# A change to a kernel

A Trainium2 kernel in raw Bass. Each change is traced through the code before it is run; then its result is given, and at the end why.

## The inputs

From the reference program:

~~~python
D_MODEL = 1024
BATCH = 1
SEQ = 256
DEPTH = 2
DEC_BATCH = 8
DEC_SEQ = 8
PAST_LEN = 256
PAGE_SIZE = 128
N_MIXERS = 2
N_ATTN_LAYERS = (DEPTH + 1) // 2
N_RET_LAYERS = DEPTH // 2
ATTN_HEADS = 16
ATTN_HEAD_DIM = 64
ATTN_WIDTH = ATTN_HEADS * ATTN_HEAD_DIM
IDX_HEADS = 8
IDX_DIM = 64
IDX_TOPK_MAX = 256
Q_BLOCK = 128
ROPE_THETA = 10000.0
ATTN_IN = 3 * ATTN_WIDTH + IDX_HEADS * IDX_DIM + IDX_DIM + IDX_HEADS
RET_HEADS = 4
RET_QK_DIM = D_MODEL // RET_HEADS
RET_V_DIM = 2 * D_MODEL // RET_HEADS
RET_CHUNK = 128
RET_IN = 2 * RET_HEADS * RET_QK_DIM + 2 * RET_HEADS * RET_V_DIM
N_EXPERTS = 16
N_GROUPS = 4
EXPERTS_PER_GROUP = N_EXPERTS // N_GROUPS
TOPK_EXPERTS = 2
EXPERT_DIM = D_MODEL // 2
DEEPNORM_ALPHA = (2 * DEPTH) ** 0.25
DEEPNORM_BETA = (8 * DEPTH) ** -0.25
LN_EPS = 1e-5
kernel_name = "hybrid_dsa_retention_moe_step"
F32 = jnp.float32
_drawn_inputs = setup_inputs
def setup_inputs(seed: int = 0) -> dict:
    key = jax.random.key(seed)
    ks = jax.random.split(key, 24)
    n_pages = PAST_LEN // PAGE_SIZE
    used = DEC_BATCH * n_pages
    pool = used + used // 4
    def nrm(k, shape, scale):
        return jax.random.normal(k, shape, F32) * scale
    return {
        'x_prompt': nrm(ks[0], (BATCH, SEQ, D_MODEL), 1.0),
        'x_sample': nrm(ks[1], (DEC_BATCH, DEC_SEQ, D_MODEL), 1.0),
        'cache_k': nrm(ks[2], (N_ATTN_LAYERS, pool, PAGE_SIZE, ATTN_HEADS, ATTN_HEAD_DIM), 1.0),
        'cache_v': nrm(ks[3], (N_ATTN_LAYERS, pool, PAGE_SIZE, ATTN_HEADS, ATTN_HEAD_DIM), 1.0),
        'cache_idx_k': nrm(ks[4], (N_ATTN_LAYERS, pool, PAGE_SIZE, IDX_DIM), 1.0),
        'state_ret': nrm(ks[5], (N_RET_LAYERS, DEC_BATCH, RET_HEADS, RET_QK_DIM, RET_V_DIM), 0.3),
        'page_table': jax.random.permutation(ks[6], pool)[:used].reshape(DEC_BATCH, n_pages).astype(jnp.int32),
        'w_in_attn': nrm(ks[7], (N_ATTN_LAYERS, D_MODEL, ATTN_IN), D_MODEL ** -0.5),
        'w_out_attn': nrm(ks[8], (N_ATTN_LAYERS, ATTN_WIDTH, D_MODEL), ATTN_WIDTH ** -0.5 * DEEPNORM_BETA),
        'w_in_ret': nrm(ks[9], (N_RET_LAYERS, D_MODEL, RET_IN), D_MODEL ** -0.5),
        'ret_norm_gain': 1.0 + nrm(ks[10], (N_RET_LAYERS, RET_HEADS * RET_V_DIM), 0.02),
        'w_out_ret': nrm(ks[11], (N_RET_LAYERS, RET_HEADS * RET_V_DIM, D_MODEL), (RET_HEADS * RET_V_DIM) ** -0.5 * DEEPNORM_BETA),
        'w_router': nrm(ks[12], (D_MODEL, N_EXPERTS), D_MODEL ** -0.5),
        'b_router': nrm(ks[13], (N_EXPERTS,), 0.01),
        'w_exp_gate': nrm(ks[14], (DEPTH, N_EXPERTS, D_MODEL, EXPERT_DIM), D_MODEL ** -0.5),
        'w_exp_up': nrm(ks[15], (DEPTH, N_EXPERTS, D_MODEL, EXPERT_DIM), D_MODEL ** -0.5),
        'w_exp_down': nrm(ks[16], (DEPTH, N_EXPERTS, EXPERT_DIM, D_MODEL), EXPERT_DIM ** -0.5 * DEEPNORM_BETA),
        'ln_gain': 1.0 + nrm(ks[17], (DEPTH, 2, D_MODEL), 0.02),
        'ln_bias': nrm(ks[18], (DEPTH, 2, D_MODEL), 0.02),
    }
def setup_inputs(seed=0):
    import zlib
    import numpy as np
    out = dict(_drawn_inputs(seed))
    spreads = {}
    factors = {'ret_norm_gain': 5.353}
    for name, (base, spread) in spreads.items():
        noise = np.random.default_rng([zlib.crc32(name.encode()), seed]).standard_normal(out[name].shape)
        drawn = base * np.exp(spread * noise) if base else spread * noise
        out[name] = __import__('jax').numpy.asarray(drawn.astype(out[name].dtype))
    for name, factor in factors.items():
        out[name] = (out[name] * factor).astype(out[name].dtype)
    return out
~~~

## The kernel

This version passes the check below. Parts that the changes do not touch are left out, as marked.

~~~python
from contextlib import ExitStack
import numpy as np
import concourse.bass as bass
from concourse import mybir
ALU = mybir.AluOpType
ACT = mybir.ActivationFunctionType
AX = mybir.AxisListType.X
F32 = mybir.dt.float32
F32R = mybir.dt.float32r
I32 = mybir.dt.int32
D = 1024
KC = D // 128
PROMPT, NSEQ, DSEQ = 256, 8, 8
SAMPLE = NSEQ * DSEQ
TOK = PROMPT + SAMPLE
ROWS = [128, 128, 64]
PAST, PAGE = 256, 128
HEADS, HD = 16, 64
# ... lines 19 to 21 left out
RH, RQ, RV = 4, 256, 512
NE, NGRP, EPG, ED = 16, 4, 4, 512
# ... lines 24 to 26 left out
BIG = 2.0 ** 120
TAKEN = -(2.0 ** 125)
W_KW = ID + IH
NRING, SLOT = 6, 4096
# ... lines 31 to 38 stand in the diff
    def load(key, s):
        place[key], before[key], held[s] = s, held.get(s), key
    def rounded(key, s):
        high[key], high_before[key], held[s] = s, held.get(s), key
    for n, u in enumerate(IN_ORDER):
# ... lines 44 to 51 left out
    for s, where in enumerate((1, 2, 0, 5, 4, 3, 1, 2)):
        load(("cache", s), where)
    load(("out", 0), 0)
    load(("out", 1), 5)
    for j in range(6):
        load(("moe0", j), j)
        held[j] = ("moe0", 3 * NE - 6 * (1 + (j < 2)) + j)
# ... lines 59 to 71 stand in the diff
        load(("moe1", j), j)
    return place, before, high, high_before
PLACE, BEFORE, HIGH, HIGH_BEFORE = plan_slots()
PARTED = [("in", u) for u in IN_ORDER] + [("rin", n) for n in range(12)] + [("rout", n) for n in range(4)]
WIDE = 256 + 2 * SAMPLE
LOW_X = KC * WIDE
# ... lines 78 to 87 left out
def last_product(unit):
    kind, u = unit
    if kind in ("moe0", "moe1"):
        p, what = u // 6, u % 6 // 2
# ... lines 92 to 97 stand in the diff
        use[key] = (bank, count[bank])
        count[bank] += 1
    def turn(name):
        for t in range(3):
# ... lines 102 to 174 left out
    moe(0)
    turn("x2")
    for n in range(8):
        for t in range(3):
# ... lines 179 to 203 stand in the diff
    turn("x3")
    moe(1)
    return use
USE = psum_uses()
# ... lines 208 to 214 stand in the diff
    pos = np.concatenate([np.arange(PROMPT), PAST + np.arange(SAMPLE) % DSEQ, np.zeros(64, int)])
    pos = pos.reshape(3, 128)
    def rope(d):
        inv = f(10000.0) ** (-np.arange(0, d, 2, dtype=f) / f(d))
        ang = pos.astype(f)[:, :, None] * inv[None, None, :]
        t = np.stack([np.cos(ang), np.sin(ang)], 2)
# ... lines 221 to 223 left out
    c = {"ident": np.eye(128), "tri": (i[:, None] < i[None, :]), "iota": np.tile(np.arange(TOK), (128, 1)),
         "first16": np.tile(NE - np.arange(NE), (128, 1)), "first4": np.tile(NGRP - np.arange(NGRP), (128, 1)),
# ... lines 226 to 248 left out
    inseq = (t64[None, :] // DSEQ == t64[:, None] // DSEQ)[:, None, :]
    sd[:64] = np.where((d8 >= 0) & inseq, np.exp(d8 * lg[None, :, None]) * ks, 0)
    c["sdecay"] = sd.reshape(128, -1)
    qd = np.exp((np.arange(DSEQ) + 1)[None, None, :] * lg[:, None, None]).repeat(2, 1)
    c["qdecay"] = np.tile(qd.reshape(1, -1), (128, 1))
# ... lines 254 to 260 stand in the diff
def nth(key, p):
    if isinstance(p, int):
        return USE[key(p)]
    (b, n1), (_, n2) = USE[key(1)], USE[key(2)]
    assert all(USE[key(i)] == (b, n1 + (i - 1) * (n2 - n1)) for i in range(1, NE // 2 - 1))
# ... lines 266 to 269 left out
    (b, n1), (_, n2) = USE[key(1)], USE[key(2)]
    assert all(USE[key(i)] == (b, n1 + (i - 1) * (n2 - n1)) for i in range(1, NE // 4))
    return b, g * (n2 - n1) + (2 * n1 - n2)
def columns(view, names):
    out, at = {}, 0
# ... lines 275 to 280 left out
        self.eng, self.sem, self.n = eng, sem, 0
# ... lines 282 to 285 left out
def build(nc, A, O):
    with ExitStack() as ctx:
        def sb(name, width, dt=F32, rows=128):
            return ctx.enter_context(nc.sbuf_tensor(name, [rows, width], dt))
        def sem(name):
            return ctx.enter_context(nc.semaphore(name))
        as_parts = {}
        def sb_with_parts(name, width):
            at = -(-nc.sbuf_base // 32) * 32
# ... lines 295 to 306 left out
        epst = sb("epst", 1)
# ... lines 308 to 311 left out
        ARENA = 22030
        narrow = nc.alloc_sbuf_tensor_at("narrow_parts", [128, KC * W_KW], F32R, offset=-(-nc.sbuf_base // 32) * 32)
        arena = sb_with_parts("arena", ARENA)
        bank = [ctx.enter_context(nc.psum_tensor(f"bank{b}", [128, 512], F32)) for b in range(8)]
# ... lines 316 to 325 left out
        at = [0]
# ... lines 327 to 351 left out
        at[0] = here + 3072
# ... lines 353 to 389 left out
        RC = columns(part(sum(RET_C.values()), 0), RET_C)
        at[0] = max(at[0], 2 * D)
        v = part(3 * RH * RV).rearrange("p (t h n) -> p t h n", t=3, h=RH)
        kt_flat = part(3 * D)
        kt = kt_flat.rearrange("p (t h d) -> p t h d", t=3, h=RH)
# ... lines 395 to 399 left out
        rst = part(3 * 20).rearrange("p (t j) -> p t j", t=3)
        innS = part(RH * 64).rearrange("p (h i) -> p h i", h=RH)
        at_kd = at[0]
        kd = part(D).rearrange("p (h d) -> p h d", h=RH)
        st_out = part(1024).rearrange("p (b n) -> p b n", b=2)
        here = at[0]
# ... lines 406 to 411 stand in the diff
        QM = part(RH * 2 * NSEQ * 32, here).rearrange("p (x s t) -> p x s t", x=RH * 2, s=NSEQ)
        bank_full = [sem(f"bank_full{b}") for b in range(8)]
        bank_free = [sem(f"bank_free{b}") for b in range(8)]
        landed = [sem(f"landed{i}") for i in range(NRING)]
        state_stored = [sem(f"state_stored{s}") for s in range(NSEQ)]
        dve_step, act_step = sem("dve_step"), sem("act_step")
        x_in, com_in, attn_c_in, ret_c_in = sem("x_in"), sem("com_in"), sem("attn_c_in"), sem("ret_c_in")
        router_in, gain_in, pages_in = sem("router_in"), sem("gain_in"), sem("pages_in")
        ln_in = [sem(f"ln_in{j}") for j in range(4)]
        ik_in = sem("ik_in")
        bro_in = sem("bro_in")
        zeroed = sem("zeroed")
        e_used, re_used = sem("e_used"), sem("re_used")
        r_ready, rk_ready = sem("r_ready"), sem("rk_ready")
        tile_stored = [sem(f"tile_stored{t}") for t in range(3)]
        v_stored, y_stored = sem("v_stored"), sem("y_stored")
        relu_used, qib_ready, bias_ready = sem("relu_used"), sem("qib_ready"), sem("bias_ready")
        qb_ready, new_kt = sem("qb_ready"), sem("new_kt")
        max_s, exp_s, p_s, o2_s = sem("max_s"), sem("exp_s"), sem("p_s"), sem("o2_s")
        max_ready, exp_ready, p_ready = sem("max_ready"), sem("exp_ready"), sem("p_ready")
        var_ready, std_ready, x_ready, y_begun = sem("var_ready"), sem("std_ready"), sem("x_ready"), sem("y_begun")
        logit_max, logit_exp, chosen_ready, most_ready = (sem("logit_max"), sem("logit_exp"), sem("chosen_ready"),
                                                          sem("most_ready"))
        oh_ready, g_ready = sem("oh_ready"), sem("g_ready")
        x_rounded, x_rest = sem("x_rounded"), sem("x_rest")
        over = [{e: sem(f"over_{e}{L}") for e in ("gate", "up", "down", "pe", "act", "dve")} for L in range(2)]
# ... lines 438 to 443 stand in the diff
        extra_landed = [sem("extra_landed0"), sem("extra_landed1")]
        ys_high, oht_ready = sem("ys_high"), sem("oht_ready")
        half_ready, silu_ready = sem("half_ready"), sem("silu_ready")
        NIN = len(IN_ORDER)
        block = ctx.enter_context(nc.Block())
        NPAIR = NE // 2
        def wait_full(eng, *key):
            b, n = USE[key]
            eng.wait_ge(bank_full[b], n + 1)
            return bank[b]
        def wait_emptied(eng, *key):
            b, n = USE[key]
            eng.wait_ge(bank_free[b], n + 1)
        def freed(key):
            return bank_free[USE[key][0]]
# ... lines 459 to 477 left out
        def weights(key):
            at = LOW_X if key == ("in", 7) else 0
            return slot(PLACE[key])[:, at:at + KC * width_of(key)].rearrange("p (k n) -> p k n", k=KC)
        def rounded(key):
            if key == ("in", 7):
                return narrow[:, :].rearrange("p (k n) -> p k n", k=KC)
            return single(slot(HIGH[key]).rearrange("p (k n) -> p k n", k=KC))
        def wait_landed(eng, key):
            eng.wait_ge(landed[PLACE[key]], LANDED[key])
        def wait_let_go(eng, key):
            if key and key[0] == "state":
                eng.wait_ge(state_stored[key[1]], 16)
            elif key and key[0] == "rout" and key[1] % 2 == 0:
# ... lines 491 to 496 stand in the diff
                return cols, roT[:, 4 * n:4 * n + 4, cols]
            return slice(320, 384), rlow[n][:, :, 256:320]
        def high_part(act, d):
            key = PARTED[d]
            wait_landed(act, key)
            wait_let_go(act, HIGH_BEFORE[key])
            for k in ([slice(0, 4), slice(4, 8)] if d == 0 else [slice(0, 8)]):
                act.activation(rounded(key)[:, k], weights(key)[:, k], ACT.Copy).then_inc(high_ready, 1)
        def low_part(dve, d):
            key = PARTED[d]
            dve.wait_ge(high_ready, d + 2)
            dve.tensor_tensor(single(weights(key)), weights(key), rounded(key), ALU.subtract).then_inc(low_ready, 1)
# ... lines 509 to 519 left out
        def expert_load(sp, L, j, p, parity=0):
# ... lines 521 to 551 left out
        def overflow_loads(sp, L):
# ... lines 553 to 558 left out
            wait_full(sp, "gate", L, NPAIR - 1)
# ... lines 560 to 562 left out
        def _(sp):
            sp.dma_start(pages[0:1, :], A["page_table"].rearrange("s g -> (s g)").rearrange("(o s) -> o s", o=1)).then_inc(pages_in, 16)
            for t in range(3):
                sp.dma_start(X[0:ROWS[t], t, :], token_rows(A["x_p"], A["x_s"], t)).then_inc(x_in, 16)
            for kind, u in STREAM:
# ... lines 568 to 574 stand in the diff
                        if L == 0:
                            overflow_loads(sp, L)
                    continue
                wait_let_go(sp, BEFORE[kind, u])
                where = PLACE[kind, u]
# ... lines 580 to 591 left out
        def _(pool):
# ... lines 593 to 612 left out
            for n in (4, 5):
                for t in range(3):
                    pool.wait_ge(r_ready, 3 * n + t + 1)
                    pool.dma_start(token_rows(O["k_p"], O["k_s"], t)[:, (n - 4) * 512:(n - 3) * 512],
                                   R[0:ROWS[t], t, :]).then_inc(tile_stored[t], 16)
            for t in range(3):
                wait_emptied(pool, "in", 7, t)
                pool.dma_start(token_rows(O["v_p"], O["v_s"], t), V[0:ROWS[t], t, :]).then_inc(v_stored, 16)
# ... lines 621 to 623 left out
            pool.wait_ge(v_stored, 3 * 16)
            pool.wait_ge(x_ready, 3)
            ln_load(1)
# ... lines 627 to 641 stand in the diff
            for t in range(3):
                pool.wait_ge(x_ready, 9 + t + 1)
                pool.dma_start(token_rows(O["y_p"], O["y_s"], t), X[0:ROWS[t], t, :]).then_inc(y_stored, 16)
            for t in range(3):
                pool.wait_ge(tile_stored[t], 3 * 16)
            for b in range(2):
                pool.wait_ge(sto_stored[b], RH * 16)
# ... lines 649 to 651 left out
        def wait_expert_landed(eng, L, j, p, parity, half):
# ... lines 653 to 661 left out
        def experts_pe(pe, L, fill, full):
# ... lines 663 to 693 left out
            def scatter(q, key_p, tiles=range(6)):
                for j in tiles:
# ... lines 696 to 699 left out
                    to, half = single(OHT[:, t * 128:t * 128 + r]), slice(h * 512, (h + 1) * 512)
# ... lines 701 to 811 left out
        def _(pe):
            def fill(key):
                b, n = USE[key]
                if n:
                    pe.wait_ge(bank_free[b], n)
                return bank[b]
            def full(key):
                return bank_full[USE[key][0]]
# ... lines 820 to 848 left out
            def project(ps, t, x, w, width=512, start=True, stop=True, halfway=None, of=(0, 1)):
                r = ROWS[t]
                for k in range(KC):
                    if k == KC // 2 and halfway:
                        halfway()
                    if len(w) == 1:
                        pairs = [(0, 0)]
                    else:
                        pairs = [(0, 0), (0, 1), (1, 0)] if t < 2 else [(1, 0), (1, 1)]
                        pairs = [(a, c) for a, c in pairs if c in of]
                    for i, (a, c) in enumerate(pairs):
                        at = dict(start=(start and k == i == 0), stop=(stop and k == KC - 1 and i == len(pairs) - 1))
                        if t < 2 or len(w) == 2:
                            last = pe.matmul(ps[:, 0:width], x(t, a, k), w[c][:, k, 0:width], **at)
                        else:
                            for j in range(2):
                                last = pe.matmul(ps[64 * j:64 * j + 64, 0:256], x(t, a, k), w[c][:, k, 256 * j:256 * j + 256], **at)
                return last
            def parts(key):
                return [rounded(key), single(weights(key))]
            def x_parts(t, part, k):
# ... lines 870 to 957 left out
            for n in range(16):
# ... lines 959 to 968 left out
                for j in range(2):
                    head = 2 * (2 * cc + j) + par
# ... lines 971 to 979 left out
            for s in range(NSEQ + 1):
# ... lines 981 to 998 left out
                if s < NSEQ:
# ... lines 1000 to 1005 left out
                    for i in range(2):
                        for g in range(4):
                            c, own = 2 * g + i, slice(32 * g, 32 * g + 32)
# ... lines 1009 to 1059 left out
            for t in range(3):
                for n in range(4):
                    wait_emptied(pe, "rturn", n, t)
                for n in range(4, 8):
                    wait_emptied(pe, "rin", n, t)
            ps = fill(("sinner",))
            for h in range(RH):
                for c in range(2):
# ... lines 1068 to 1078 stand in the diff
                wait_landed(pe, ("state", s))
                st = weights(("state", s))
                for c in range(2):
                    for h in range(RH):
                        last = pe.matmul(so[g][32 * h:32 * h + 32, :], QM[:, 2 * h + c, s, :], st[:, 2 * h + c, :],
# ... lines 1084 to 1096 stand in the diff
                for c in range(2):
                    last = pe.matmul(ps[:, 256:384], rkT[:, 2 * h + c, 128:256], rqT[:, 2 * h + c, 128:256], start=(c == 0), stop=(c == 1))
                last.then_inc(full(("inner", h)), 1)
                if h == 0:
                    pe.wait_ge(kd_ready, 1)
                for c in range(2):
                    ps = fill(("rstate", h, c))
                    for t in range(2):
                        last = pe.matmul(ps[:, :], kt[:, t, h, c * 128:(c + 1) * 128], v[:, t, h, :], start=(t == 0), stop=(t == 1))
                    last.then_inc(full(("rstate", h, c)), 1)
                wait_emptied(pe, "inner", h)
                ps = fill(("ro", h, 0))
                pe.matmul(ps[:, :], inn[:, 0:128], v[:, 0, h, :], start=True, stop=True).then_inc(full(("ro", h, 0)), 1)
# ... lines 1110 to 1128 stand in the diff
                    if u == 0 and kh == 1:
                        for t in range(3):
                            turn_o(3, t)
                    pe.wait_ge(low_ready, NIN + 12 + 2 * u + kh)
# ... lines 1133 to 1204 left out
        def _(act):
            step = Chain(act, act_step)
            def copy(out, in_):
                return act.activation(out, in_, ACT.Copy)
# ... lines 1209 to 1219 left out
            def staged(key, t, out, func=ACT.Copy, width=512):
                ps = wait_full(act, *key)
                if t < 2:
                    act.activation(out[:, 0:width], ps[:, 0:width], func).then_inc(freed(key), 1)
                    return
                copy(out[0:64, 0:width], ps[0:64, 0:width]).then_inc(half_ready, 1)
                if func != ACT.Copy:
                    wait_emptied(act, *key)
                    act.activation(out[0:64, 0:width], out[0:64, 0:width], func).then_inc(silu_ready, 1)
# ... lines 1229 to 1287 left out
            for n in range(16 + 2):
# ... lines 1289 to 1293 left out
                if n < 16:
# ... lines 1295 to 1297 left out
                    for j in range(2):
                        last = act.activation(P[:, n % 3, j * nk:(j + 1) * nk], P[:, n % 3, j * nk:(j + 1) * nk], ACT.Exp,
                                              bias=small[:, c + 2 + j:c + 3 + j], scale=HD ** -0.5, accum_out=small[:, c + 4 + j:c + 5 + j])
# ... lines 1301 to 1307 left out
            for s in range(NSEQ + 1):
# ... lines 1309 to 1315 left out
                if s:
# ... lines 1317 to 1319 left out
                    copy(PT[0:64, b % 2, 256:384], ps[0:64, 256:384]).then_inc(freed(("pturn_s", b)), 1)
                if s < NSEQ:
# ... lines 1322 to 1324 left out
                    act.activation(P[:, s % 2, 0:KEYS], ps[:, 0:KEYS], ACT.Exp, bias=small[:, c + 1:c + 2], scale=HD ** -0.5,
                                   accum_out=small[:, c + 2:c + 3]).then_inc(freed(("sattn", s)), 1)
            norm_act(act, 0)
            turned("x1")
            experts_act(act, 0)
# ... lines 1330 to 1338 stand in the diff
                        if k >= 2:
                            act.wait_ge(re_used, k - 1)
                        staged(("rin", n, t), t, RE[:, k % 2, :])
                    else:
                        staged(("rin", n, t), t, v[:, t, n - 4, :])
                    if 0 < n <= 4:
                        i, r = n - 1, ROWS[t]
# ... lines 1346 to 1391 stand in the diff
            turned("x3")
            experts_act(act, 1)
            norm_act(act, 3)
        def bass_step(a, start, count, stride, width):
            part, _ = a.ap[0], a.ap[1]
            return bass.AP(a.tensor, a.offset + start, [list(part), [stride, count], [1, width]])
        def experts_dve(dve, L, step):
# ... lines 1399 to 1500 left out
            def pair(p, parity, group, first=False, final=False):
# ... lines 1502 to 1524 left out
                for h in range(2):
                    ps, free = nth_full(lambda x, h=h: ("down", L, x, h), p)
                    dve.wait_ge(ys_high, p * 2 + (2 * NPAIR * L + h + 1))
                    half = slice(h * 512, (h + 1) * 512)
# ... lines 1529 to 1571 left out
        def _(dve):
# ... lines 1573 to 1590 left out
            def fold(count, key, out, width=512):
                dve.wait_ge(half_ready, count)
                ps, out = bank[USE[key][0]], out[0:64, 0:width]
                dve.tensor_tensor(out, out, ps[64:128, 0:width], ALU.add).then_inc(freed(key), 1)
# ... lines 1595 to 1652 left out
            for qt in range(2):
                nk = 128 * (qt + 1)
                for cc in range(2):
                    for par in range(2):
                        wait_emptied(dve, "index", qt, cc, par)
                        for j in range(2):
                            head = 2 * (2 * cc + j) + par
# ... lines 1660 to 1707 left out
            def scale(n):
# ... lines 1709 to 1775 left out
            def norm(L, k):
                j = 2 * L + k
                def summed(t, u):
                    r = ROWS[t]
                    ps = wait_full(dve, "proj", L, t, u)
                    parts = [(u * 512, 512, 0)] if t < 2 or L else [(u * 512, 256, 0), (u * 512 + 256, 256, 64)]
# ... lines 1782 to 1849 left out
            dve.tensor_tensor(kp, kp, RC["kdecay"].unsqueeze(2).to_broadcast([128, 2 * RH, RQ]), ALU.mult).then_inc(kd_ready, 1)
# ... lines 1851 to 1854 left out
            dve.wait_ge(rk_ready, 12)
            step(dve.memset(QM, 0.0))
            decay = RC["qdecay"].rearrange("p (x q) -> p x q", x=2 * RH)
            for s in range(NSEQ):
                last = dve.tensor_tensor(QM[:, :, s, 8 * (s % 4):8 * (s % 4) + 8], rqT[:, :, PROMPT + 8 * s:PROMPT + 8 * s + 8],
# ... lines 1860 to 1894 stand in the diff
                   .then_inc(freed(("inner", h)), 1)
                for t in range(2):
                    ps = wait_full(dve, "ro", h, t)
                    step(dve.bn_stats(rst[:, t, 0:6], ps[:, :]))
                    last = dve.bn_aggr(rst[:, t, 12:14], rst[:, t, 0:6])
# ... lines 1900 to 1913 stand in the diff
                cols = gated_places(n, t)[0]
                if n == 2 and t == 0:
                    for c in range(2):
# ... lines 1917 to 1946 stand in the diff
            norm(1, 1)
INS = {"x_p": lambda a: a["x_prompt"].reshape(PROMPT, D), "x_s": lambda a: a["x_sample"].reshape(SAMPLE, D),
       **{n: (lambda a, n=n: a[n]) for n in ("cache_k", "cache_v", "cache_idx_k", "state_ret", "page_table", "w_in_attn",
# ... lines 1950 to 1969 left out
~~~

## The check

Each version is built for the chip and then run in the instruction-level simulator with its race detector on. The run must end, and the outputs must be finite and agree with the reference within bounds. A version can fail by a data race, a semaphore race, a deadlock, NaN or inf, wrong values, a read of memory that it has not written, or a refusal by the build. The simulator fills memory that was never written with NaN and refuses most reads of bytes that still belong to an earlier tile. The race detector takes semaphore waits and drains, with what follows from them, as order. Queue order serves between TensorE's matmuls and transposes, except in the row-tile case below; on another engine it does not order a compute instruction's write after an earlier compute instruction's read, whatever the distance. It also counts as data races, when nothing orders them, two engines on one PSUM bank and 32-partition quadrant, reads included; two matmuls from different row tiles of one tiling mode into one bank and quadrant; and two Pool instructions in which different Q7 cores both read or both write the same 16 partitions, the cores being counted from each operand's start partition. A wait on an engine's compute instruction covers its earlier compute instructions. Most reads of SBUF or PSUM bytes last written under another tensor's name are refused, padding included.

## Change 1, to the kernel above

~~~diff
--- before.py
+++ after.py
@@ -31,8 +31,9 @@
 IN_ORDER = (6, 7, 0, 1, 2, 3, 4, 5)
 STREAM = ([("in", u) for u in IN_ORDER] + [("cache", s) for s in range(NSEQ)]
           + [("out", u) for u in range(2)] + [("moe0", n) for n in range(3 * NE)]
-          + [("rin", u) for u in range(8)] + [("state", s) for s in range(NSEQ)]
-          + [("rin", u) for u in range(8, 12)] + [("rout", u) for u in range(4)]
+          + [("rin", u) for u in range(8)] + [("state", 0), ("rin", 8), ("state", 1), ("state", 2), ("state", 3)]
+          + [("rin", 9), ("state", 4), ("state", 5), ("state", 6), ("rin", 10), ("state", 7), ("rin", 11)]
+          + [("rout", u) for u in range(4)]
           + [("moe1", n) for n in range(3 * NE)])
 def plan_slots():
     place, before, high, high_before, held = {}, {}, {}, {}, {}
@@ -59,13 +60,17 @@
     for n in range(8):
         load(("rin", n), n % 3)
         rounded(("rin", n), 4 + n % 2)
-    for s, where in enumerate((2, 0, 1, 4, 5, 2, 0, 1)):
-        load(("state", s), where)
-    for n, where, copy_at in ((8, 4, 5), (9, 2, 0), (10, 1, 4), (11, 5, 2)):
-        load(("rin", n), where)
-        rounded(("rin", n), copy_at)
+    for s in range(3):
+        load(("state", s), (2, 1, 5)[s])
+    for n, s in ((8, 3), (9, 5), (10, 7)):
+        load(("rin", n), 0)
+        rounded(("rin", n), 4)
+        for i in range(s, min(s + 2, NSEQ)):
+            load(("state", i), (2, 1, 5)[i % 3])
+    load(("rin", 11), 5)
+    rounded(("rin", 11), 2)
     held[3] = ("rin", 11)
-    for n, where, copy_at in ((0, 0, 1), (1, 4, 5), (2, 2, 3), (3, 0, 1)):
+    for n, where, copy_at in ((0, 0, 4), (1, 1, 3), (2, 5, 2), (3, 0, 4)):
         load(("rout", n), where)
         rounded(("rout", n), copy_at)
     for j in range(6):
@@ -92,6 +97,7 @@
         return (("gate", "up", "down")[what], int(kind[3]), p) + ((1,) if what == 2 else ())
     return {"in": ("in", IN_ORDER.index(u) if kind == "in" else 0, 2), "cache": ("pv_s", u), "out": ("proj", 0, 2, u),
             "rin": ("rin", u, 2), "rout": ("proj", 1, 2, u // 2)}[kind]
+TURNS_O = [(0, 0), (0, 1), (1, 0), (1, 1), (0, 2), (1, 2)] + [(n, t) for n in (2, 3) for t in range(3)]
 def psum_uses():
     count, use = [0] * 8, {}
     def take(key, bank):
@@ -179,25 +185,35 @@
             take(("rin", n, t), (3 * n + t) % 4)
             if 0 < n <= 4:
                 take(("rturn", n - 1, t), 4 + (3 * n + t) % 2)
+    def state(s):
+        for j in range(8):
+            take(("update", s, j), ((5, 0, 1, 2) if s % 3 == 2 else (3, 4, 5, 2))[j % 4])
+    def head(h):
+        take(("inner", h), 0)
+        take(("rstate", h, 0), 1)
+        take(("rstate", h, 1), 2)
+        take(("ro", h, 0), 3)
+        take(("ro", h, 1), 4)
     take(("sinner",), 1)
     take(("so", 0), 6)
     take(("so", 1), 7)
-    for s in range(NSEQ):
-        for j in range(8):
-            take(("update", s, j), 2 + j % 4)
-    for h in range(RH):
-        take(("inner", h), 0)
-        take(("rstate", h, 0), 4)
-        take(("rstate", h, 1), 5)
-        take(("ro", h, 0), 2 if h % 2 == 0 else 6)
-        take(("ro", h, 1), 3 if h % 2 == 0 else 7)
+    head(0)
     for n in range(4):
-        for t in range(3):
-            take(("rin", 8 + n, t), (3 * n + t) % 4)
-            if n:
-                take(("oturn", n - 1, t), 4 + (3 * n + t) % 2)
-    for t in range(3):
-        take(("oturn", 3, t), (5, 7, 5)[t])
+        take(("rin", 8 + n, 0), 0)
+        if n < 3:
+            state(3 * n)
+        take(("rin", 8 + n, 1), 1)
+        if n == 2:
+            state(7)
+        take(("rin", 8 + n, 2), 2)
+        if n < 2:
+            state(3 * n + 1)
+        if n < 3:
+            head(n + 1)
+        if n < 2:
+            state(3 * n + 2)
+    for i, (n, t) in enumerate(TURNS_O):
+        take(("oturn", n, t), 5 + i % 3)
     for u in range(2):
         for t in range(3):
             take(("proj", 1, t, u), 2 * t + u)
@@ -208,7 +224,7 @@
 COMMON = {"ident": 128, "tri": 128, "iota": TOK, "first16": NE, "first4": NGRP, "valid": 3}
 ATTN_C = {"rope": 3 * 2 * 32, "causal": 512, "scausal": KEYS, "rep": 128, "ofseq": NSEQ,
           "wsel": NSEQ * 64, "hrep": 64, "hsel": 4}
-RET_C = {"rrope": 3 * 2 * 128, "decay": RH * 256, "sdecay": RH * 64, "qdecay": 2 * RH * DSEQ,
+RET_C = {"rrope": 3 * 2 * 128, "sdecay": RH * 64, "decay": RH * 256, "qdecay": 2 * RH * DSEQ,
          "kdecay": 2 * RH, "ksel": NSEQ * RH}
 def constants():
     f = np.float32
@@ -254,7 +270,7 @@
     kd = 255 - i[:, None, None] - 128 * np.arange(2)[None, :, None]
     c["kdecay"] = (np.exp(kd * lg[None, None, :]) * ks).reshape(128, -1)
     k8 = np.exp((DSEQ - 1 - i % DSEQ)[:, None, None] * lg[None, None, :]) * ks
-    c["ksel"] = np.where((i[:, None] // DSEQ == np.arange(NSEQ)[None, :])[:, :, None], k8, 0).reshape(128, -1)
+    c["ksel"] = np.where((i[:, None] % SAMPLE // DSEQ == np.arange(NSEQ)[None, :])[:, :, None], k8, 0).reshape(128, -1)
     pack = lambda names: np.concatenate([np.asarray(c[n], f).reshape(128, names[n]) for n in names], 1)
     return pack(COMMON), pack(ATTN_C), pack(RET_C)
 GAMMA8 = [float(np.exp(DSEQ * np.log(1.0 - 2.0 ** (-5.0 - h)))) for h in range(RH)]
@@ -406,6 +422,7 @@
         RE = part(1024).rearrange("p (b n) -> p b n", b=2)
         rropeA = part(512)
         RR = part(1024).rearrange("p (b n) -> p b n", b=2)
+        SG = [arena[:, 512:1024], arena[:, at[0] - 512:at[0]]]
         rlow = [kt_flat[:, n * 4 * WIDE:(n + 1) * 4 * WIDE] for n in range(2)]
         rlow += [arena[:, at_kd:at_kd + 4 * WIDE], arena[:, here + 1024:here + 1024 + 4 * WIDE]]
         rlow = [a.rearrange("p (c t) -> p c t", c=4) for a in rlow]
@@ -438,6 +455,7 @@
         sto_stored = [sem("sto_stored0"), sem("sto_stored1")]
         rvar, rstd, rnmr, o_ready = sem("rvar"), sem("rstd"), sem("rnmr"), sem("o_ready")
         qm_ready, kd_ready, go_ready = sem("qm_ready"), sem("kd_ready"), sem("go_ready")
+        twice_ready, sample_go = sem("twice_ready"), sem("sample_go")
         high_ready, low_ready, first_low_ready, x_high = (sem("high_ready"), sem("low_ready"), sem("first_low_ready"),
                                                           sem("x_high"))
         ro_high, ro_ready, rout_used = sem("ro_high"), sem("ro_ready"), sem("rout_used")
@@ -491,6 +509,13 @@
                 eng.wait_ge(rout_used, key[1] // 2 + 1)
             elif key:
                 wait_full(eng, *last_product(key))
+        def sample_gate(n):
+            if n < 2:
+                return arena[64 * n:64 * n + 64, 0:512]
+            return v[64:128, 2, n, :]
+        def update_of(j):
+            h, c = 2 * (j // 4) + j % 2, j // 2 % 2
+            return h, c, slice(64 * (j % 2), 64 * (j % 2) + 64)
         def gated_places(n, t):
             if t < 2:
                 cols = slice(t * 128, t * 128 + 128)
@@ -568,7 +593,7 @@
                 if kind in ("moe0", "moe1"):
                     if u == 0:
                         L = int(kind[3])
-                        for j in ((4, 3, 1, 2, 0, 5), (4, 5, 2, 3, 0, 1))[L]:
+                        for j in ((4, 3, 1, 2, 0, 5), (1, 3, 2, 5, 0, 4))[L]:
                             wait_let_go(sp, BEFORE[kind, j])
                             sp.dma_start(expert_slot(j), expert_weights(L, j // 2, j % 2)).then_inc(landed[j], 16)
                         expert_loads(sp, L)
@@ -627,15 +652,25 @@
             pool.wait_ge(x_ready, 6)
             pool.dma_start(arena[:, 0:sum(RET_C.values())], A["c_ret"]).then_inc(ret_c_in, 16)
             pool.dma_start(gain, A["ret_norm_gain"][0].rearrange("(c p) -> p c", p=128), allow_slow_non_contiguous=True).then_inc(gain_in, 16)
-            for s in range(NSEQ):
+            def store_state(s):
                 wait_emptied(pool, "update", s, 7)
                 pool.dma_start(O["state_s"][s].rearrange("h (c p) n -> p (h c) n", p=128),
                                weights(("state", s))).then_inc(state_stored[s], 16)
-            for n in range(2 * RH):
-                wait_emptied(pool, "rstate", n // 2, n % 2)
-                pool.dma_start(O["state_p"][n // 2, (n % 2) * 128:(n % 2 + 1) * 128, :], st_out[:, n % 2, :]).then_inc(sto_stored[n % 2], 16)
-            wait_emptied(pool, "inner", RH - 1)
-            pool.wait_ge(kd_ready, NSEQ + 1)
+            def store_prompt_state(h):
+                for c in range(2):
+                    wait_emptied(pool, "rstate", h, c)
+                    pool.dma_start(O["state_p"][h, c * 128:(c + 1) * 128, :], st_out[:, c, :]).then_inc(sto_stored[c], 16)
+            store_prompt_state(0)
+            for n in range(2):
+                store_state(3 * n)
+                store_state(3 * n + 1)
+                store_prompt_state(n + 1)
+                store_state(3 * n + 2)
+            store_state(6)
+            store_state(7)
+            store_prompt_state(3)
+            pool.wait_ge(go_ready, 8)
+            pool.wait_ge(sample_go, 4)
             ln_load(2)
             pool.wait_ge(x_ready, 9)
             ln_load(3)
@@ -1068,11 +1103,12 @@
                     last = pe.matmul(ps[0:64, h * 64:(h + 1) * 64], rkT[:, 2 * h + c, PROMPT:TOK], rqT[:, 2 * h + c, PROMPT:TOK],
                                      start=(c == 0), stop=(c == 1))
             last.then_inc(full(("sinner",)), 1)
-            wait_emptied(pe, "sinner")
-            pe.wait_ge(qm_ready, 1)
             so = [fill(("so", g)) for g in range(2)]
-            for s in range(NSEQ):
+            def state(s):
                 g = s // 4
+                if s == 0:
+                    wait_emptied(pe, "sinner")
+                    pe.wait_ge(qm_ready, 1)
                 if s % 4 == 0:
                     for h in range(RH):
                         pe.matmul(so[g][32 * h:32 * h + 32, :], innS[0:64, h, 32 * g:32 * g + 32], v[0:64, 2, h, :], start=True, stop=False)
@@ -1084,13 +1120,15 @@
                                          start=False, stop=(s % 4 == 3 and c == 1))
                 if s % 4 == 3:
                     last.then_inc(full(("so", g)), 1)
+                if s == 0:
+                    pe.wait_ge(twice_ready, 5)
                 pe.wait_ge(kd_ready, s + 2)
                 for j in range(8):
-                    h, c = j // 2, j % 2
+                    h, c, own = update_of(j)
                     ps = fill(("update", s, j))
-                    pe.matmul(ps[:, :], kd[0:64, h, c * 128:(c + 1) * 128], v[0:64, 2, h, :],
+                    pe.matmul(ps[:, :], kd[own, h, c * 128:(c + 1) * 128], v[own, 2, h, :],
                               start=True, stop=True).then_inc(full(("update", s, j)), 1)
-            for h in range(RH):
+            def head(h):
                 ps = fill(("inner", h))
                 for c in range(2):
                     pe.matmul(ps[:, 0:256], rkT[:, 2 * h + c, 0:128], rqT[:, 2 * h + c, 0:256], start=(c == 0), stop=(c == 1))
@@ -1110,19 +1148,39 @@
                 ps = fill(("ro", h, 1))
                 pe.matmul(ps[:, :], inn[:, 128:256], v[:, 0, h, :], start=True, stop=False)
                 pe.matmul(ps[:, :], inn[:, 256:384], v[:, 1, h, :], start=False, stop=True).then_inc(full(("ro", h, 1)), 1)
+            def gate(n, t):
+                if t == 0:
+                    pe.wait_ge(low_ready, NIN + 8 + n)
+                project(fill(("rin", 8 + n, t)), t, x_parts, parts(("rin", 8 + n))).then_inc(full(("rin", 8 + n, t)), 1)
             def turn_o(n, t):
-                pe.wait_ge(go_ready, 3 * n + t + 1)
+                if t < 2:
+                    pe.wait_ge(go_ready, 2 * n + t + 1)
+                else:
+                    pe.wait_ge(sample_go, n + 1)
                 ps = fill(("oturn", n, t))
                 r = ROWS[t]
                 for c in range(4):
                     last = pe.transpose(ps[:, c * 128:c * 128 + r], v[0:r, t, n, c * 128:(c + 1) * 128], ident[0:r, 0:r])
                 last.then_inc(full(("oturn", n, t)), 1)
-            for n in range(4):
-                pe.wait_ge(low_ready, NIN + 8 + n)
-                for t in range(3):
-                    project(fill(("rin", 8 + n, t)), t, x_parts, parts(("rin", 8 + n))).then_inc(full(("rin", 8 + n, t)), 1)
-                    if n:
-                        turn_o(n - 1, t)
+            head(0)
+            for n in range(3):
+                gate(n, 0)
+                state(3 * n)
+                gate(n, 1)
+                if n == 2:
+                    state(7)
+                gate(n, 2)
+                if n < 2:
+                    state(3 * n + 1)
+                head(n + 1)
+                if n < 2:
+                    state(3 * n + 2)
+            for t in range(3):
+                gate(3, t)
+                for i in (2 * t, 2 * t + 1):
+                    turn_o(*TURNS_O[i])
+            for t in range(3):
+                turn_o(2, t)
             for u in range(2):
                 banks = [fill(("proj", 1, t, u)) for t in range(3)]
                 for kh in range(2):
@@ -1330,9 +1388,10 @@
             high_part(act, NIN)
             norm_act(act, 1)
             turned("x2")
+            def twice(x):
+                copy(x[64:128], x[0:64]).then_inc(twice_ready, 1)
             for n in range(8):
-                if n < 7:
-                    high_part(act, NIN + n + 1)
+                high_part(act, NIN + n + 1)
                 for t in range(3):
                     k = 3 * n + t
                     if n < 4:
@@ -1346,46 +1405,78 @@
                         ps = wait_full(act, "rturn", i, t)
                         dst = (rqT if i < 2 else rkT)[:, 4 * (i % 2):4 * (i % 2) + 4, t * 128:t * 128 + r]
                         copy(dst, ps[:, :].rearrange("p (c t) -> p c t", c=4)[:, :, 0:r]).then_inc(freed(("rturn", i, t)), 1)
-            high_part(act, NIN + 8)
-            for g in range(2):
-                act.wait_ge(rvar, g + 1)
-                act.activation(rst[:, 2, 14:15], rst[:, 2, 13:14], ACT.Sqrt, bias=epst[:, 0:1]).then_inc(rstd, 1)
-                act.wait_ge(rnmr, g + 1)
-                for h in range(RH):
-                    ps = bank[USE["so", g][0]]
-                    o = 32 * h
-                    last = act.activation(v[32 * g:32 * g + 32, 2, h, :], ps[o:o + 32, :], ACT.Identity,
-                                          bias=rst[o:o + 32, 2, 16:17], scale=rst[o:o + 32, 2, 15:16])
-                last.then_inc(freed(("so", g)), 1)
-            for h in range(RH):
+                if n == 4:
+                    act.wait_ge(rk_ready, 12)
+                    twice(kt[:, 2, :, :])
+                if n > 4:
+                    wait_emptied(act, "rin", n - 1, 2)
+                    twice(v[:, 2, n - 5, :])
+            wait_emptied(act, "rin", 7, 2)
+            twice(v[:, 2, 3, :])
+            def deviation(rows, count):
+                act.wait_ge(rvar, count)
+                act.activation(rst[:, rows, 14:15], rst[:, rows, 13:14], ACT.Sqrt, bias=epst[:, 0:1]).then_inc(rstd, 1)
+                act.wait_ge(rnmr, count)
+            def head(h):
                 for c in range(2):
                     ps = wait_full(act, "rstate", h, c)
                     if h:
                         act.wait_ge(sto_stored[c], 16 * h)
                     copy(st_out[:, c, :], ps[:, :]).then_inc(freed(("rstate", h, c)), 1)
-                act.wait_ge(rvar, 2 + h + 1)
-                act.activation(rst[:, 0:2, 14:15], rst[:, 0:2, 13:14], ACT.Sqrt, bias=epst[:, 0:1]).then_inc(rstd, 1)
-                act.wait_ge(rnmr, 2 + h + 1)
+                if h:
+                    high_part(act, NIN + 8 + h)
+                deviation(slice(0, 2), h + 1)
                 for t in range(2):
                     ps = wait_full(act, "ro", h, t)
                     act.activation(v[:, t, h, :], ps[:, :], ACT.Identity, bias=rst[:, t, 16:17], scale=rst[:, t, 15:16])\
                        .then_inc(freed(("ro", h, t)), 1)
+            def sample_outputs():
+                for g in range(2):
+                    deviation(slice(2, 3), RH + g + 1)
+                    for h in range(RH):
+                        ps = bank[USE["so", g][0]]
+                        o = 32 * h
+                        last = act.activation(v[32 * g:32 * g + 32, 2, h, :], ps[o:o + 32, :], ACT.Identity,
+                                              bias=rst[o:o + 32, 2, 16:17], scale=rst[o:o + 32, 2, 15:16])
+                    last.then_inc(freed(("so", g)), 1)
+            def gate(n, t):
+                key = ("rin", 8 + n, t)
+                ps = wait_full(act, *key)
+                if t < 2:
+                    k = 2 * n + t
+                    if k >= 2:
+                        act.wait_ge(go_ready, k - 1)
+                    act.activation(SG[t], ps[:, :], ACT.Silu).then_inc(freed(key), 1)
+                    return
+                if n == 2:
+                    wait_full(act, "update", NSEQ - 1, 7)
+                copy(sample_gate(n), ps[0:64, :]).then_inc(half_ready, 1)
+                wait_emptied(act, *key)
+                act.activation(sample_gate(n), sample_gate(n), ACT.Silu).then_inc(silu_ready, 1)
             def round_gated(n, t):
                 wait_emptied(act, "oturn", n, t)
                 cols, high = gated_places(n, t)
                 copy(single(high), rlow[n][:, :, cols]).then_inc(ro_high, 1)
-            for n in range(4):
-                high_part(act, NIN + 9 + n)
+            wait_emptied(act, "sinner")
+            head(0)
+            for n in range(3):
                 for t in range(3):
-                    k = 3 * n + t
-                    if k >= 2:
-                        act.wait_ge(go_ready, k - 1)
-                    staged(("rin", 8 + n, t), t, RE[:, k % 2, :], func=ACT.Silu)
-                    if n:
-                        round_gated(n - 1, t)
+                    gate(n, t)
+                head(n + 1)
+            sample_outputs()
+            gate(3, 0)
+            high_part(act, NIN + 12)
+            for i in (0, 1):
+                round_gated(*TURNS_O[i])
+            gate(3, 1)
+            for i in (2, 3):
+                round_gated(*TURNS_O[i])
+            gate(3, 2)
+            for i in (4, 5):
+                round_gated(*TURNS_O[i])
             high_part(act, NIN + 13)
-            for t in range(3):
-                round_gated(3, t)
+            for i in range(6, 12):
+                round_gated(*TURNS_O[i])
             for n in (14, 15):
                 high_part(act, NIN + n)
             norm_act(act, 2)
@@ -1860,35 +1951,34 @@
                                          decay, ALU.mult)
             last.then_inc(qm_ready, 1)
             for n in (5, 6, 7):
-                if n == 6:
-                    low_part(dve, NIN + 7)
+                if n > 5:
+                    low_part(dve, NIN + n + 1)
                 fold(NIN + n + 1, ("rin", n, 2), v[:, 2, n - 4, :])
             ps = wait_full(dve, "sinner")
             dve.tensor_tensor(innS[0:64].rearrange("p h i -> p (h i)"), ps[0:64, 0:256], RC["sdecay"][0:64, :], ALU.mult)\
                .then_inc(freed(("sinner",)), 1)
             ksel = RC["ksel"].rearrange("p (s h) -> p s h", s=NSEQ)
-            for s in range(NSEQ):
-                if s:
+            def keys_of(s):
+                if s == 0:
+                    dve.wait_ge(twice_ready, 1)
+                else:
                     wait_full(dve, "update", s - 1, 7)
-                dve.tensor_tensor(kd[0:64], kt[0:64, 2], ksel[0:64, s, :].unsqueeze(2).to_broadcast([64, RH, RQ]), ALU.mult)\
-                   .then_inc(kd_ready, 1)
+                dve.tensor_tensor(kd, kt[:, 2], ksel[:, s, :].unsqueeze(2).to_broadcast([128, RH, RQ]), ALU.mult).then_inc(kd_ready, 1)
+            def state(s):
                 st = weights(("state", s))
                 for j in range(8):
+                    h, c, _ = update_of(j)
                     ps = wait_full(dve, "update", s, j)
-                    dve.scalar_tensor_tensor(out=st[:, j, :], in0=st[:, j, :], scalar=GAMMA8[j // 2], in1=ps[:, :],
+                    dve.scalar_tensor_tensor(out=st[:, 2 * h + c, :], in0=st[:, 2 * h + c, :], scalar=GAMMA8[h], in1=ps[:, :],
                                              op0=ALU.mult, op1=ALU.add).then_inc(freed(("update", s, j)), 1)
-            for g in range(2):
-                ps = wait_full(dve, "so", g)
-                if g:
-                    wait_emptied(dve, "so", 0)
-                step(dve.bn_stats(rst[:, 2, 0:6], ps[:, :]))
-                dve.bn_aggr(rst[:, 2, 12:14], rst[:, 2, 0:6]).then_inc(rvar, 1)
-                dve.wait_ge(rstd, g + 1)
-                step(dve.reciprocal(rst[:, 2, 15:16], rst[:, 2, 14:15]))
-                dve.scalar_tensor_tensor(out=rst[:, 2, 16:17], in0=rst[:, 2, 12:13], scalar=-1.0, in1=rst[:, 2, 15:16],
+                if s < NSEQ - 1:
+                    keys_of(s + 1)
+            def scales(rows, count):
+                dve.wait_ge(rstd, count)
+                step(dve.reciprocal(rst[:, rows, 15:16], rst[:, rows, 14:15]))
+                dve.scalar_tensor_tensor(out=rst[:, rows, 16:17], in0=rst[:, rows, 12:13], scalar=-1.0, in1=rst[:, rows, 15:16],
                                          op0=ALU.mult, op1=ALU.mult).then_inc(rnmr, 1)
-            wait_emptied(dve, "so", 1)
-            for h in range(RH):
+            def head(h):
                 ps = wait_full(dve, "inner", h)
                 dve.tensor_tensor(inn[:, 0:256], ps[:, 0:256], RC["decay"][:, h * 256:(h + 1) * 256], ALU.mult)
                 dve.tensor_tensor(inn[:, 256:384], ps[:, 256:384], RC["decay"][:, h * 256:h * 256 + 128], ALU.mult)\
@@ -1900,14 +1990,28 @@
                     if t == 0:
                         step(last)
                 last.then_inc(rvar, 1)
-                dve.wait_ge(rstd, 2 + h + 1)
-                step(dve.reciprocal(rst[:, 0:2, 15:16], rst[:, 0:2, 14:15]))
-                dve.scalar_tensor_tensor(out=rst[:, 0:2, 16:17], in0=rst[:, 0:2, 12:13], scalar=-1.0, in1=rst[:, 0:2, 15:16],
-                                         op0=ALU.mult, op1=ALU.mult).then_inc(rnmr, 1)
-                for t in range(2):
-                    wait_emptied(dve, "ro", h, t)
-                if h == 1:
-                    low_part(dve, NIN + 8)
+                scales(slice(0, 2), h + 1)
+            def sample_outputs():
+                for g in range(2):
+                    ps = wait_full(dve, "so", g)
+                    if g:
+                        wait_emptied(dve, "so", 0)
+                    step(dve.bn_stats(rst[:, 2, 0:6], ps[:, :]))
+                    dve.bn_aggr(rst[:, 2, 12:14], rst[:, 2, 0:6]).then_inc(rvar, 1)
+                    scales(slice(2, 3), RH + g + 1)
+                wait_emptied(dve, "so", 1)
+            def gate(n, t):
+                wait_emptied(dve, "rin", 8 + n, t)
+                wait_emptied(dve, "ro", n, t)
+                dve.tensor_tensor(v[:, t, n, :], v[:, t, n, :], SG[t], ALU.mult).then_inc(go_ready, 1)
+            def half(n):
+                dve.wait_ge(half_ready, NIN + 8 + n + 1)
+                key = ("rin", 8 + n, 2)
+                dve.tensor_tensor(sample_gate(n), sample_gate(n), bank[USE[key][0]][64:128, :], ALU.add).then_inc(freed(key), 1)
+            def sample_gated(n):
+                dve.wait_ge(silu_ready, n + 1)
+                dve.tensor_tensor(v[0:64, 2, n, :], v[0:64, 2, n, :], sample_gate(n), ALU.mult).then_inc(sample_go, 1)
+                dve.wait_ge(sample_go, n + 1)
             def gained(n, t):
                 ps = wait_full(dve, "oturn", n, t)
                 r = ROWS[t]
@@ -1917,30 +2021,54 @@
                         dve.wait_ge(sto_stored[c], 16 * RH)
                 dve.tensor_tensor(rlow[n][:, :, cols], ps[:, :].rearrange("p (c t) -> p c t", c=4)[:, :, 0:r],
                                   gain[:, 4 * n:4 * n + 4].unsqueeze(2).to_broadcast([128, 4, r]), ALU.mult).then_inc(freed(("oturn", n, t)), 1)
-            def gated_low(n, t):
-                dve.wait_ge(ro_high, 3 * n + t + 1)
+            def gated_low(i):
+                n, t = TURNS_O[i]
+                dve.wait_ge(ro_high, i + 1)
                 cols, high = gated_places(n, t)
                 dve.tensor_tensor(single(rlow[n][:, :, cols]), rlow[n][:, :, cols], single(high),
                                   ALU.subtract).then_inc(ro_ready, 1)
+            keys_of(0)
+            head(0)
+            for n in range(3):
+                gate(n, 0)
+                state(3 * n)
+                gate(n, 1)
+                if n == 2:
+                    state(7)
+                half(n)
+                if n < 2:
+                    state(3 * n + 1)
+                head(n + 1)
+                low_part(dve, NIN + 9 + n)
+                if n < 2:
+                    state(3 * n + 2)
+            sample_outputs()
+            for n in range(3):
+                sample_gated(n)
             dve.wait_ge(gain_in, 16)
-            for n in range(4):
-                low_part(dve, NIN + 9 + n)
-                for t in range(3):
-                    k, r = 3 * n + t, ROWS[t]
-                    if t == 2:
-                        fold(NIN + 8 + n + 1, ("rin", 8 + n, t), RE[:, k % 2, :])
-                        dve.wait_ge(silu_ready, n + 1)
-                    wait_emptied(dve, "rin", 8 + n, t)
-                    dve.tensor_tensor(v[0:r, t, n, :], v[0:r, t, n, :], RE[0:r, k % 2, :], ALU.mult).then_inc(go_ready, 1)
-                    if n:
-                        gained(n - 1, t)
-                        if k > 3:
-                            gated_low((k - 4) // 3, (k - 4) % 3)
-            for t in range(3):
-                gained(3, t)
-                gated_low((8 + t) // 3, (8 + t) % 3)
-            gated_low(3, 2)
-            for n in (13, 14, 15):
+            gate(3, 0)
+            low_part(dve, NIN + 12)
+            for i in (0, 1):
+                gained(*TURNS_O[i])
+            gate(3, 1)
+            for i in (0, 1):
+                gated_low(i)
+            for i in (2, 3):
+                gained(*TURNS_O[i])
+            half(3)
+            sample_gated(3)
+            for i in range(4, 6):
+                gated_low(i - 2)
+                gained(*TURNS_O[i])
+            for i in (4, 5):
+                gated_low(i)
+            low_part(dve, NIN + 13)
+            for i in range(6, 12):
+                gained(*TURNS_O[i])
+                if i > 6:
+                    gated_low(i - 1)
+            gated_low(11)
+            for n in (14, 15):
                 low_part(dve, NIN + n)
             norm(1, 0)
             experts_dve(dve, 1, step)
~~~

### Trace

1. Hunks in order.
- `STREAM`: state loads interleaved with `rin` 8–11.
- `plan_slots`: states in slots 2,1,5; `rin` 8–10 at slot 0, copy at 4; `rin` 11 at 5, copy at 2; `rout` at (0,4),(1,3),(5,2),(0,4).
- `TURNS_O`: new order of the `oturn` tiles.
- `psum_uses`: banks for `update`, head tiles, `rin` 8–11, `oturn`.
- `RET_C`: `sdecay` now at arena 768:1024, `decay` at 1024:2048.
- `ksel`: repeated for partitions 64–127.
- `SG`: arena 512:1024 and the last 512 of `RR`.
- Semaphores `twice_ready`, `sample_go`.
- `sample_gate`, `update_of`.
- SP: `moe1` load order.
- Pool: store order; waits before `ln_load(2)`.
- PE: `state`, `head`, `gate`, `turn_o`; updates alternate row tiles 0 and 64.
- ACT: `twice`, earlier `high_part(NIN+8)`, `gate`, `sample_outputs`.
- DVE: `keys_of`, `state`, `gate`, `half`, `sample_gated`, `gated_low(i)`.

2. Does take order match PE order per bank? `psum_uses` gives head0, rin(8,0), s0, rin(8,1), rin(8,2), s1, head1, s2, and likewise for n=1. For n=2 it gives rin(10,0), s6, rin(10,1), s7, rin(10,2), head3. PE agrees. PE then mixes `gate(3,t)` (banks 0–2) with `oturn` (banks 5–7); these are disjoint. The orders match.

3. Slot plan. Slot 2 holds s0, s3, s6, copy rin11, copy rout2. Slot 1 holds s1, s4, s7, rout1. Slot 5 holds s2, s5, rin11, rout2. Slot 0 holds rin8, 9, 10, rout0, rout3. Slot 4 holds the copies of rin8, 9, 10, rout0, rout3. `STREAM` loads each slot in that order.
- s0 waits rin5's last product; s1 waits rin7; s2 waits `held[5]` = rin7; rin8 waits rin6.
- Last holders: slot 1 and 3 rout1, 2 and 5 rout2, 0 and 4 rout3, matching `(1, 3, 2, 5, 0, 4)`.
- Can SP block on s3 ahead of rin9? s3 needs `state_stored[0]`; Pool first does `store_prompt_state(0)` (ACT head0), then waits update(0,7) emptied. Both precede PE's `gate(1,0)`. s6 needs store_state(3), which follows PE state(3), needing s3 and rin9, both loaded earlier. s7 needs store 4, rin11 store 5. No cycle.

4. `low_ready` counts. PE waits `NIN+8+n` for d=`NIN+8+n`, which would be one short if every d incremented `low_ready`. The passing code uses the same constant with `first_low_ready` existing for d=0; the d=0 lines are left out. With that offset, d brings the count to d. DVE order: NIN+7 (n=6), NIN+8 (n=7), NIN+9..11, 12, 13, 14, 15, ascending. ACT order: NIN+1..8, then `head(h)` gives 9, 10, 11, then 12, 13, 14, 15; `high_ready >= d+2` still names d.

5. Early `high_part(NIN+8)`: at n=7 ACT waits rin8 landed and copy slot 4 let go by rin6's last product. rin8 follows s0 in `STREAM` and waits rin6 tile 2 full. PE produces that without ACT's n=7 work. DVE `low_part(NIN+8)` at n=7 precedes fold of rin7, and ACT's high part precedes its staging of rin7: no cycle.

6. ACT `head(h)`'s `high_part(NIN+8+h)`. h=1: needs rin(8,2) full, earlier on PE. h=3: rin11 landed (store 5) and slot 2 freed by `state_stored[6]`; Pool stores 6 after update(6,7), before `store_prompt_state(3)`. ACT head(h) waits `sto_stored[c] >= 16h`; Pool issues prompt store 1 after states 0, 1, which DVE finishes before head1. Prompt store 2 follows state 4; ACT head3 comes later. Closed.

7. Bank cycles. State 2 uses banks 5,0,1,2 after head1; bank 1 and 2 are freed by ACT's `rstate` copies, bank 0 by DVE `inner`. DVE reaches `state(2)` after `head(1)`, which needs `rstd` from ACT after `high_part(NIN+9)`; satisfied per step 6. State 0 uses bank 3, freed by ACT `ro(0,0)`, after `rnmr` from DVE head0. State 1 uses bank 2 after rin(8,2), freed by DVE `half(0)`, which precedes `state(1)`. ACT `gate(2,2)` waits update(7,7) full; PE runs state 7 before gate(2,2). Nothing blocks.

8. Row tiles into one bank. Updates j alternate row tiles; each bank reuse goes through `fill`, waiting on `bank_free`. The `so` banks differ. `innS[0:64, ...]` against `v[0:64, 2, h, :]` has K=64, written with `start=True` into `so[g]`, followed by K=128 `QM` matmuls; all start at row 0, so no second row tile. `so` writes and row-64 updates use different banks.

9. `twice`. Five increments: kt, then v heads 0,1,2, then 3. `twice(v[:, 2, n-5])` follows `wait_emptied(act, "rin", n-1, 2)`, the DVE fold of that head. It writes 64:128 while PE reads `v[0:64]`: disjoint. `keys_of(0)` waits count 1; PE waits 5. Was `kt[64:128, 2]` touched by DVE earlier? Those lines are left out. `rk_ready >= 12` at n=4: the increments are left out; DVE waits the same value before its folds of n=5.., and the rotations of n<4 depend on ACT stagings issued earlier.

10. `SG[0]` = arena 512:1024 covers the tail of `rrope` and `sdecay`. ACT writes it in `gate(0,0)` after `wait_emptied(act, "sinner")`, whose increment sits on the DVE read of `sdecay`, covering earlier DVE rope reads. `sample_gate(0/1)` in arena 0:512 is covered likewise. `decay` at 1024 stays intact for head3. `SG[1]` overlays `RR[:,1]` (allocation partly omitted); its readers precede the retention stage, and PE's `rturn` turns are awaited by ACT. Is `QM`, at `here` with width 2048, overlapped? `RE` and `rropeA` and `RR` span 2560 from `here` if sequential, so `SG[1]` is 2048:2560, just past `QM`. `rlow[3]` spans here+1024 for 4·384=1536, ending at 2560, overlapping `SG[1]`.

11. That overlap. `gained(3,t)` writes `rlow[3]` after DVE `gate(3,1)` read `SG[1]`. Queue order alone does not cover it, but `gained(3,t)` waits `oturn(3,t)` full, which PE issues after `go_ready >= 7`; for t=0 that covers gate(3,0) only. PE earlier ran `turn_o(2,t)` after `gate(3,2)`. A stronger link: `sample_gated(3)` ends with `dve.wait_ge(sample_go, 4)`, a wait on a later DVE instruction, covering gate(3,1). Closed. `QM` readers on PE are covered by `so` full.

12. `SG` reuse: ACT waits `go_ready >= k-1`, the DVE read of gate k−2 on the same t. Correct.

13. `sample_gate(n)` for n≥2 is `v[64:128, 2, n]`, overwritten after update(7,7) full; n=3 follows on ACT after that wait. ACT `sample_outputs` overwrites `v[0:64, 2]` after the same wait. Ordered.

14. Operand legality. `half(0)`: SBUF 0:64 plus PSUM 64:128, as `fold` does; one SBUF input. `sample_gated(n)`: `dve.tensor_tensor(v[0:64, 2, n, :], v[0:64, 2, n, :], sample_gate(n), ALU.mult)`. For n=0 both start at partition 0. For n=1 the second is `arena[64:128, 0:512]`; for n=2,3 it is `v[64:128, 2, n, :]`. Two SBUF inputs start at partitions 0 and 64. The Trainium skill, VectorE: DVE Perf Modes, states that the compiler back end compares the start partitions of the SBUF inputs of `tensor_tensor` and refuses the instruction with NCC_IBIR297 when they differ. The added `dve.wait_ge(sample_go, n + 1)` guards only the hang described there, not the refusal.

15. Remaining. `rst` reuse: DVE `head(h+1)` overwrites `rst[:,0:2]` after `gate(h,t)` waited `ro(h,t)` emptied. `rvar` counts run 1–4, then 5–6, on both engines. `rlow[0/1]` over `kt_flat` and `rlow[2]` over `kd` are written after `oturn` full, which follows PE's reads; DVE's `keys_of(7)` read is covered through `kd_ready`. Pool's `ln_load(2)` waits `go_ready` 8 and `sample_go` 4.

16. Weighing. No race or deadlock follows from the printed lines. The mismatched start partitions in `sample_gated(1..3)` hold on every schedule and arise at build time, before simulation. The forecast is a refusal by the build.

Verdict before the run: the build refuses it (chance of passing: 30 in 100).

### Result

The version passed the check. It also gave the right result on a Trainium2 chip.

## Why change 1 passed

A near version failed with a data race:

~~~text
RaceCondition: Serialization hazard (Vector (DVE) instruction with SBUF inputs in different quadrants then Vector (DVE) read through the second SBUF read interface): the earlier instruction is DVE instruction #835 and engine DVE is only synchronized with DVE instructions through #832 when the current instruction issues; the earlier instruction's two SBUF tensor inputs start in different quadrants (groups of 32 partitions), the current one has two SBUF tensor inputs or may run in a two-port perf mode (trn2: and reads a quadrant of the earlier one's second input), and the engine does not wait until it is empty before any instruction after the earlier one, the current one included: it can hang. [cut]
~~~

From that version to this one:

~~~diff
--- before.py
+++ after.py
@@ -2012,4 +2012,5 @@
                 dve.wait_ge(silu_ready, n + 1)
                 dve.tensor_tensor(v[0:64, 2, n, :], v[0:64, 2, n, :], sample_gate(n), ALU.mult).then_inc(sample_go, 1)
+                dve.wait_ge(sample_go, n + 1)
             def gained(n, t):
                 ps = wait_full(dve, "oturn", n, t)
~~~

The riskiest access is in `sample_gated(n)`: `dve.tensor_tensor(v[0:64, 2, n, :], v[0:64, 2, n, :], sample_gate(n), ALU.mult)`. For n=0 both inputs start at partition 0. For n=1 the second input is `arena[64:128, 0:512]`, and for n=2 and 3 it is `v[64:128, 2, n, :]`, so two SBUF inputs start in different quadrants.

The deciding rule comes from the message and from the Trainium skill, VectorE: DVE Perf Modes. On trn2 such an instruction can hang with a later Vector instruction that reads a quadrant of its second input, as its own second SBUF input or, with only one SBUF input, in a two-port perf mode, unless a wait on it, a drain or a held instruction comes after it, the later one included.

`dve.wait_ge(sample_go, n + 1)` waits on the multiply's own increment, so it finishes before the next Vector instruction issues. The near version lacks that line. The message names only #835 and synchronization through #832. The pair is likely `sample_gated(2)` then `gate(3, 0)`. By the page's model `sample_gated(2)` is itself held, because its second input starts at partition 64 while the first input of `sample_gated(1)` started at 0, so it is not exposed to `sample_gated(1)`. `gate(3, 0)` is not held: its inputs and output all start at 0, and its second input `SG[0]` spans all 128 partitions, including 64 to 127. Its waits on ACT reach back only to the last `scales` instruction, three Vector instructions before `sample_gated(2)`, which fits #832 and #835 if waits are not counted. The near version on a chip: not run.

The same page says the compiler back end refuses differing start partitions with NCC_IBIR297. The result disagrees: this kernel built and gave the right result on a chip. Nothing printed explains the difference.

The trace in hindsight. Step 14 found the right instruction and the right line, then set the line aside: "The added `dve.wait_ge(sample_go, n + 1)` guards only the hang described there, not the refusal." Step 16 then made the refusal the forecast, leaving 30 in 100 for a pass. Both assumed that the NCC_IBIR297 check applies to this build.

The printed code pointed the other way. No other new DVE multiply is followed by a wait on its own increment, and this one stands after exactly the form that the page's hang rule describes, a rule about instructions that reach a chip. That did not prove the build accepts it, but the refusal should have ranked as possible, not as the forecast. No step tested the instructions after the multiply: `sample_gated(2)`, `gate(3, 0)` and `gated_low(2)`, each covered by the wait.

One small correction to step 10: the allocations of `RE`, `rropeA` and `RR` are printed in the diff's context, and the offsets 2048:2560 hold on recount.

To carry over. When a change gives a Vector instruction two SBUF inputs that start in different quadrants, check the next Vector instructions for a shared quadrant on their second input, or on their one SBUF input if they may run in a two-port perf mode, and look for a wait on the first one's own increment. In this raw Bass build the form was accepted, so the NCC_IBIR297 refusal is not certain there.
